# A change to a kernel

A Trainium2 kernel in raw Bass. Each change is traced through the code before it is run; then its result is given, and at the end why.

## The inputs

From the reference program:

~~~python
D_MODEL = 1024
BATCH = 1
SEQ = 256
DEPTH = 1
D_MIX = D_MODEL
ATTN_WIDTH = D_MIX // 2
CONV_WIDTH = D_MIX - ATTN_WIDTH
N_HEADS = 8
HEAD_DIM = ATTN_WIDTH // N_HEADS
CONV_KERNEL = 31
MOBA_BLOCK = 256
MOBA_TOPK = 3
Q_CHUNK = 64
ROPE_THETA = 10000.0
D_FF = -(-8 * D_MODEL // (3 * 256)) * 256
EPS = 1e-6
D_IN = 3 * ATTN_WIDTH + 2 * CONV_WIDTH
DEPTH_2 = 2
CHUNK = 64
HEAD_DIM_2 = 64
D_FF_2 = 2816
Q_BLOCK = 128
DSA_Q_BLOCK = 32
A_HEADS = D_MODEL // (4 * HEAD_DIM_2)
A_VDIM = 2 * HEAD_DIM_2
B_HEADS = D_MODEL // (2 * HEAD_DIM_2)
IDX_HEADS = 8
IDX_DIM = 32
TOPK_MAX = 256
C_HEADS = D_MODEL // HEAD_DIM_2
C_LEFT_CHUNKS = 8
MAX_REL = 256
REL_TABLE = MAX_REL + CHUNK
MIX_WIDTH = A_HEADS * A_VDIM + B_HEADS * HEAD_DIM_2
EVEN_SIZES = (2 * A_HEADS * HEAD_DIM_2, 2 * A_HEADS * HEAD_DIM_2, A_HEADS * A_VDIM,
              B_HEADS * HEAD_DIM_2, B_HEADS * HEAD_DIM_2, B_HEADS * HEAD_DIM_2,
              IDX_HEADS * IDX_DIM, IDX_DIM, IDX_HEADS)
def setup_inputs(seed=0):
    out = dict(first_inputs(seed))
    for name, value in second_inputs(seed + 1).items():
        if name != "x":
            out[name + "_2"] = value
    return out
def setup_inputs(seed=0):
    import zlib
    import numpy as np
    out = dict(_drawn_inputs(seed))
    spreads = {}
    factors = {'q_norm_g': 7.378,
     'k_norm_g': 6.8,
     'even_subln_2': 64.0,
     'odd_rel_bias_2': 4.661,
     'glu_b': 2.872,
     'conv_ln_g': 3.061,
     'norm2_g': 3.788,
     'norm_g_2': 3.266}
    for name, (base, spread) in spreads.items():
        noise = np.random.default_rng([zlib.crc32(name.encode()), seed]).standard_normal(out[name].shape)
        drawn = base * np.exp(spread * noise) if base else spread * noise
        out[name] = __import__('jax').numpy.asarray(drawn.astype(out[name].dtype))
    for name, factor in factors.items():
        out[name] = (out[name] * factor).astype(out[name].dtype)
    return out
~~~

## The kernel

This version passes the check below. Parts that the changes do not touch are left out, as marked.

~~~python
import math
from contextlib import ExitStack
import numpy as np
import concourse.bass as bass
from concourse import mybir
F32 = mybir.dt.float32
F32R = mybir.dt.float32r
ALU = mybir.AluOpType
ACT = mybir.ActivationFunctionType
AX = mybir.AxisListType
P = 128
S = 256
T = S // P
# ... lines 14 to 47 left out
def build(nc, a, out, phases):
    stack = ExitStack()
    with stack:
        def sb(name, shape, dt=F32):
# ... lines 52 to 75 left out
        psum = stack.enter_context(nc.psum_tensor("psum", [P, 8, 512], F32))
        bank = [psum[:, i, :] for i in range(8)]
        def wv(at, *shape):
            n = int(np.prod(shape))
            v = ws[:, at:at + n]
            if len(shape) == 1:
                return v
            names = "abcd"[:len(shape)]
            return v.rearrange(f"p ({' '.join(names)}) -> p {' '.join(names)}",
                               **{c: s for c, s in zip(names, shape)})
        xn = wv(0, T, D)
        junk = wv(5120, 2, D)
        f_s = wv(3072, 2, 512)
        f_p = wv(4096, 2, 512)
        f_b = wv(2048, 2, 2, S)
        yg = wv(7168, T, D)
        p_rows, w_rows = wv(9216, P)[0:a["param_rows"].shape[0], :], wv(9344, P)[0:4 * TAPS, :]
        lam_in, qk_g = wv(9472, 256), wv(9728, 2, 64)
        g_line, ones = wv(7168, D)[0:1, :], wv(8192, P)[0:1, :]
        qsq = wv(2304, 512)
        s_buf, p_buf, pt_buf = wv(0, 2, 384), wv(768, 2, 384), wv(1536, 2, 384)
# ... lines 97 to 100 left out
        def attention_plan(heads, q, k, v, o, mask, h0, bias=False):
            return dict(heads=heads, q=q, k=k, v=v, o=o, mask=mask, h0=h0, bias=bias, scale=1.0 if bias else 0.125,
# ... lines 103 to 109 left out
        h0 = 0
        for ph in phases:
            if ph["kind"] != "mix":
                continue
            if ph["which"] == "first":
                k, q, v = wv(6008, 4, S), wv(7032, 4, S), wv(8056, T, HW)
                V = dict(hpad=wv(2816, 4, S + TAPS - 1), acc=wv(3960, 4, S), sig=wv(0, 4, S), product=wv(4984, 2, 2, S), z=wv(2816, 4, S),
                         sq=g_row.rearrange("p (c s) -> p c s", c=4), o=[wv(7032 + 512 * g, T, 256) for g in range(2)],
                         t1=g_row[:, 0:512], t2=g_row[:, 512:1024], qr=g_pre.rearrange("p (b t n) -> p b t n", b=2, t=T),
                         diag=wv(9080, 8, P))
                V["L"] = attention_plan(8, lambda h, q=q: heads64(q, h), lambda h, k=k: heads64(k, h),
                                        lambda h, kt, v=v: v[:, kt, 64 * h:64 * h + wide4(h)],
                                        lambda h, t: bank[6 + h // 4][:, 256 * t + 64 * (h % 4):256 * t + 64 * (h % 4) + wide4(h)],
                                        table_mask(masks[:, 128:256], masks[:, 0:256]), h0)
                h0 += 8
                w = a["w_in"][0]
                glu = lambda i: [(w, 3 * HW + HW * (1 - c) + UC * i, UC, (("glu_g", "glu_a")[c], i)) for c in range(2)]
                keys = lambda i: (w, HW + UC * i, UC, ("rope", 64, k[:, 2 * i:2 * i + 2, :], 1))
                queries = lambda i: (w, UC * i, UC, ("rope", 64, q[:, 2 * i:2 * i + 2, :], 0))
                val = lambda i: (w, 2 * HW + UC * i, UC, ("v", v[:, :, UC * i:UC * (i + 1)]))
                ph["units"] = glu(0) + glu(1) + [keys(0), queries(0), keys(1), val(0), queries(1), val(1)]
                ph["bank"] = [0, 1] * 5
                def row_scale(h, t):
                    at = root_at(2 * (h // 4) + 1) + 4 * t + h % 4
                    return st[:, at:at + 1]
                V["L"]["row_scale"] = row_scale
                ph["w_out"] = a["w_out"][0]
            elif ph["which"] == "even":
                bq, bk, aq, ak = (wv(2560 + 1024 * i, 4, S) for i in range(4))
                av, bv = wv(6656, T, HW), wv(7680, T, HW)
                iq, ik = wv(8704, 2, S), wv(9216, S)
                sel = wv(9472, 384)
                V = dict(iq=iq, ik=ik, ikz=wv(2560, 4, S), rel=wv(7680, 2, 384), sel=sel, iw=wv(9856, T, 8),
                         oa=[wv(4608 + 512 * g, T, 256) for g in range(2)], oa1=[wv(5632 + 512 * g, T, 256) for g in range(2)],
                         ob=[wv(2560 + 512 * g, T, 256) for g in range(2)],
                         t1=g_row[:, 0:512], t2=g_row[:, 512:1024], qr=g_pre.rearrange("p (b t n) -> p b t n", b=2, t=T))
                V["L"] = attention_plan(
                    16, lambda h: heads64((aq, bq)[h // 8], h % 8), lambda h: heads64((ak, bk)[h // 8], h % 8),
                    lambda h, kt: (av[:, kt, 128 * (h // 2):128 * (h // 2) + 128] if h < 8
                                   else bv[:, kt, 64 * h - 512:64 * h - 512 + wide4(h)]),
                    lambda h, t: (bank[6 + h % 2][:, 256 * t + 128 * (h // 2 % 2):256 * t + 128 * (h // 2 % 2) + 128] if h < 8
# ... lines 151 to 158 stand in the diff
                b_qk, a_qk = (wv(2560 + 2048 * i, 2, 4, S) for i in range(2))
                def turned(c0, qk, i):
                    tile_rows = lambda t: qk[:, :, 2 * i:2 * i + 2, t * P:(t + 1) * P].rearrange("p u c s -> p c u s")
                    return [(w, c0 + HW * t + UC * i, UC, ("rope", 64, tile_rows(t), t)) for t in range(T)]
                val = lambda c0, dst, i: [(w, c0 + UC * i, UC, ("v", dst[:, :, UC * i:UC * (i + 1)]))]
                ph["units"] = ([(w, 6 * HW, IC, ("rope", 32, iq, None)), (w, 6 * HW + IC, IC, ("tail", 32, ik, None))]
                               + turned(0, a_qk, 0) + val(2 * HW, av, 0) + turned(0, a_qk, 1) + val(2 * HW, av, 1)
                               + turned(at, b_qk, 0) + val(at + 2 * HW, bv, 0) + turned(at, b_qk, 1) + val(at + 2 * HW, bv, 1))
                ph["bank"] = [1, 1, 0, 3] + [j % 2 for j in range(10)]
                ph["pairs"] = [2, 5, 8, 11]
                ph["w_out"] = a["even_w_out_2"][0]
            else:
                q, k, v = wv(2304, 8, S), wv(4352, 8, S), wv(6400, T, D)
                bias = wv(8448, 4, 256)
                V = dict(bias=bias, q=q, k=k, v=v, part=masks[:, :].rearrange("p (a s) -> p a s", a=2))
                def reversed_bias(h, t):
                    n = P * (t + 1)
                    b = bias[:, h % 4, 0:n]
                    return bass.AP(b.tensor, b.offset + n - 1, [list(b.ap[0]), [-1, n]])
                V["L"] = attention_plan(16, lambda h: heads64(q, h), lambda h: heads64(k, h),
                                        lambda h, kt: v[:, kt, 64 * h:64 * h + wide4(h)],
                                        lambda h, t: bank[6 + h // 4 % 2][:, 256 * t + 64 * (h % 4):256 * t + 64 * (h % 4) + wide4(h)],
                                        reversed_bias, h0, bias=True)
                V["L"].update(s_bank=lambda h: bank[4 - h % 2], scaled=0)
                h0 += 16
                w = a["odd_w_in_2"][0]
                ph["bank"] = [0, 2, 1, 3]
                ph["pairs"] = [0, 2]
                ph["units"] = ([(w, 2 * D + UC * i, UC, ("v", v[:, i % 2, HW * (i // 2):HW * (i // 2 + 1)].rearrange("p (a s) -> p a s", a=2)))
                                for i in range(4)]
                               + [(w, D * kind + UC * i, UC, ("c",)) for i in range(4) for kind in range(2)])
                ph["w_out"] = a["odd_w_out_2"][0]
            ph["views"] = V
        raw_in = [sem(f"raw_in{i}") for i in range(RAWS)]
        half_in = sem("half_in")
        half_hi = sem("half_hi")
# ... lines 195 to 242 left out
        bank_free = [sem(f"bank_free{i}") for i in range(4)]
        roped = sem("roped")
        rope_T = sem("rope_T")
        rope_kept = sem("rope_kept")
# ... lines 247 to 260 left out
        nmax_ok = sem("nmax_ok")
# ... lines 262 to 283 left out
        for ph in phases:
# ... lines 285 to 289 left out
            elif ph["kind"] == "mix":
                ph["r0"] = n_rope
# ... lines 292 to 294 left out
                ph["left"] = []
                for j, u in enumerate(ph["units"]):
                    widths[n_units + j] = u[2]
                    if ph["which"] == "odd" and j >= 4:
                        continue
                    b = ph["bank"][j]
                    uses[b] += 1
                    ph["left"].append(uses[b])
                n_units += len(ph["units"]) + 4
            ph["after"] = n_units
            ph["lo0"] = n_lo
            if ph.get("take") in ("add", "post"):
                ph["x0"] = n_x
                n_x += 2 * T
            n_lo += {"edge": 2 * T * (ph.get("g") is not None), "ffn": 0, "mix": 4}[ph["kind"]]
            n_rstd += {"edge": T * (ph.get("take") == "post") + T * (ph.get("g") is not None), "ffn": 0,
                       "mix": {"first": 5, "even": 2}.get(ph.get("which"), 0)}[ph["kind"]]
            ph["rstd"] = n_rstd
        N_UNITS = n_units
        for ph, following in zip(phases, phases[1:]):
            ph["xb"] = (0, 2) if following["kind"] == "ffn" else (6, 4)
            if ph["kind"] == "edge":
                following["edge"] = ph
                ph["lend"] = following.get("which") == "even"
            else:
                ph["next"], following["early"] = following, ph["kind"] == "ffn"
        GLU_B, DW_B, LN_G, LN_B = 0, 8, 12, 16
        PARTS = CHUNKS + 1
        WIDE = CHUNKS - 3
        def col_src(w, c0, nc_=UC):
            return w.rearrange("(k p) n -> p k n", p=P)[:, :, bass.ds(c0, nc_)]
        def row_src(w, r0):
            return w[bass.ds(r0, UC), :].rearrange("(r p) n -> p r n", p=P)
        def raw_view(n, w, by_rows=False):
            v = raw[:, n % RAWS, 0:KT * w]
            return v.rearrange("p (r n) -> p r n", r=2) if by_rows else v.rearrange("p (k n) -> p k n", k=KT)
        def halves_of(b):
            v = psum[:, b:b + 2, :]
            return v[:, :, 0:S], v[:, :, S:2 * S]
# ... lines 334 to 340 stand in the diff
        ACT_CT, ACT_PE, DVE_PE = 1, 3, 2
        SINGLES = 11
        PE_TAPS = {ACT_PE: range(20, TAPS), DVE_PE: range(28, TAPS)}
        PIECES = [(ct, tap, min(tap + 4, TAPS)) for ct in (ACT_PE, DVE_PE) for tap in range(PE_TAPS[ct].start, TAPS, 4)]
        DVE_TAPS = ([(tap, 0) for tap in range(11)]
                    + [(tap + 11 * (ct == 0), ct) for tap in range(TAPS - 11) for ct in (2, 0)]
                    + [(tap, 2) for tap in range(TAPS - 11, PE_TAPS[DVE_PE].start)])
        block = stack.enter_context(nc.Block())
        @block.sync
        def _(sp):
            def load(n, src, width=UC, by_rows=False, turn=0):
                if n >= RAWS:
                    sp.wait_ge(lo_done, n - RAWS + 1 + SLOTS * turn)
                sp.dma_start(raw_view(n, width, by_rows), src).then_inc(raw_in[n % RAWS], 16)
            for t in range(T):
                sp.dma_start(x_sb[:, t, :], a["x"][0, t * P:(t + 1) * P, :]).then_inc(x_in[t], 16)
            for ph in phases:
                n = ph["n0"]
                if ph["kind"] == "mix":
                    for w, c0, width, _ in ph["units"]:
                        if n == 0:
                            src = col_src(w, c0)
                            sp.dma_start(raw_view(0, UC)[:, 0:KT // 2, :], src[:, 0:KT // 2, :]).then_inc(half_in, 16)
                            sp.dma_start(raw_view(0, UC)[:, KT // 2:KT, :], src[:, KT // 2:KT, :]).then_inc(raw_in[0], 16)
                        else:
                            load(n, col_src(w, c0, width), width)
                        n += 1
                    for r in range(4):
                        load(n, row_src(ph["w_out"], r * UC), by_rows=True)
                        n += 1
                elif ph["kind"] == "ffn":
                    load(n, col_src(ph["wg"], 0))
                    load(n + 1, col_src(ph["wu"], 0))
                    with sp.Fori(0, CHUNKS // 2) as i:
                        for j in range(2):
                            m = n + 2 + 3 * j
# ... lines 377 to 383 left out
        def _(act):
# ... lines 385 to 543 left out
            def keep_rope(role, b):
# ... lines 545 to 552 left out
                nc.scalar.activation(role[2], src, ACT.Copy).then_inc(rope_kept, 1)
            def keep_unit(ph, j):
                act.wait_ge(*item_done(ph, j))
                b = ph["bank"][j]
                nc.scalar.activation(ph["units"][j][3][1], bank[b][:, :].rearrange("p (a s) -> p a s", a=2), ACT.Copy)\
                    .then_inc(bank_free[b], 1)
            def keep_pt(L, h):
                act.wait_ge(pt_done, L["h0"] + h + 1)
                if h >= 2:
                    act.wait_ge(o_done, L["h0"] + h - 1)
                nc.scalar.activation(pt_buf[:, h % 2, :], bank[5][:, 0:384], ACT.Copy).then_inc(pt_kept, 1)
            def exps(L, h):
                act.wait_ge(nmax_ok, L["h0"] + h + 1)
                if h >= 2:
                    act.wait_ge(pt_done, L["h0"] + h - 1)
# ... lines 568 to 571 left out
            def mix_first(ph):
# ... lines 573 to 575 left out
                def gate(j):
# ... lines 577 to 582 left out
                    ins.then_inc(bank_free[b], 1)
                def taps(n):
                    for tap in range(made[0], made[0] + n):
                        for i, ct in enumerate((ACT_CT, ACT_PE)):
# ... lines 587 to 590 left out
                            if at == 0:
                                act.wait_ge(bank_free[1], ph["left"][1 + 2 * i])
# ... lines 593 to 656 left out
                group_hi(0, 6)
# ... lines 658 to 663 left out
                group_hi(1, 7)
# ... lines 665 to 678 left out
            def mix_even(ph):
                V, n0 = ph["views"], ph["n0"]
                L, units, r0 = V["L"], ph["units"], ph["r0"]
                def kept(u):
                    r = seen.get(id(rope_T), 0) - r0
# ... lines 684 to 689 left out
                def squares(g):
                    act.wait_ge(diff_ok, g + 1)
                    for t in range(T):
                        for q in range(2):
                            i = 32 + 4 * g + 2 * t + q
                            one = slice(q * P, (q + 1) * P)
                            nc.scalar.activation(V["oa1"][g][:, t, one], V["oa"][g][:, t, one], ACT.Square, scale=P ** -0.5,
# ... lines 697 to 700 left out
                act.wait_ge(rope_kept, r0 + 2)
# ... lines 702 to 707 left out
                keep_unit(ph, 4)
                kept(3)
                relu(2)
                relu(3)
                relu(4)
                relu(5)
                relu(6)
                relu(7)
                split_to(n0 + 10)
                exps(L, 0)
                kept(5)
                keep_pt(L, 0)
                exps(L, 1)
                split_to(n0 + 11)
                keep_pt(L, 1)
                exps(L, 2)
                kept(6)
                keep_unit(ph, 7)
                keep_pt(L, 2)
                exps(L, 3)
                split_to(n0 + 12)
                keep_pt(L, 3)
                exps(L, 4)
                keep_pt(L, 4)
                exps(L, 5)
                split_to(n0 + 13)
                keep_pt(L, 5)
                exps(L, 6)
                kept(8)
                keep_pt(L, 6)
                exps(L, 7)
                keep_pt(L, 7)
                squares(0)
                split_to(n0 + 14)
                kept(9)
                act.wait_ge(idx_added, 16)
# ... lines 744 to 750 stand in the diff
                kept(11)
                keep_pt(L, 9)
                exps(L, 10)
                split_to(n0 + 16)
                kept(12)
                keep_pt(L, 10)
                exps(L, 11)
                split_to(n0 + 17)
                keep_unit(ph, 13)
                group_hi(1, 7)
                keep_pt(L, 11)
                exps(L, 12)
                keep_pt(L, 12)
                exps(L, 13)
                split_to(n0 + 18)
                exps(L, 14)
                group_hi(2, 6)
                keep_pt(L, 13)
                exps(L, 15)
                keep_pt(L, 14)
                split_to(n0 + 19)
                keep_pt(L, 15)
                split_to(n0 + 20)
                group_hi(3, 7)
            def group_hi(g, b, L=None):
                if L:
                    act.wait_ge(o_done, L["h0"] + 4 * g + 4)
                else:
                    act.wait_ge(o_T, nx(o_T))
                if g < 2:
                    nc.scalar.activation(f_hi[:, g, :], bank[b][:, :], ACT.Copy).then_inc(t_hi_ok, 1)
                else:
                    nc.scalar.activation(t_hi[:, 2 * g:2 * g + 2, :], bank[b].rearrange("p (a s) -> p a s", a=2), ACT.Copy).then_inc(t_hi_ok, 1)
            def mix_odd(ph):
                V, n0 = ph["views"], ph["n0"]
                L = V["L"]
# ... lines 787 to 793 left out
                for i in range(16):
# ... lines 795 to 804 left out
                    if i >= 8 and i % 4 == 0:
                        group_hi(i // 4 - 2, 6 + i // 4 % 2, L)
# ... lines 807 to 812 left out
                group_hi(2, 6, L)
# ... lines 814 to 819 left out
                group_hi(3, 7, L)
# ... lines 821 to 833 left out
        def _(pool):
# ... lines 835 to 864 left out
            def pad(L, h):
                if h >= 2:
                    pool.wait_ge(s_done, L["h0"] + h - 1)
                nc.gpsimd.tensor_scalar(L["qz"][h % 2], L["q2"](h), st[:, 60 + h % 2:61 + h % 2], None, ALU.mult).then_inc(qz_ok, 1)
            for ph in phases:
# ... lines 870 to 898 left out
                        cols = tap_col.rearrange("p (k c) -> p k c", c=4)
                        for p in range(built[0], built[0] + n):
                            if p >= 2:
                                pool.wait_ge(piece_done, p - 1)
                            ct, lo, hi = PIECES[p]
                            shape = [P, hi - lo, P]
                            nc.gpsimd.tensor_tensor(V["diag"][:, 4 * (p % 2):4 * (p % 2) + hi - lo, :],
                                                    ident[:, :].unsqueeze(1).broadcast_to(shape),
                                                    cols[:, lo:hi, ct:ct + 1].broadcast_to(shape), ALU.mult).then_inc(diag_made, 1)
                        built[0] += n
                    def root(r):
                        inv_root(st[:, root_at(r):root_at(r) + 8])
                    pool.wait_ge(ident_in, 16)
                    pool.wait_ge(params_ok, 2)
                    pool.wait_ge(setup_done, 1)
                    build(2)
                    add(10)
                    root(0)
                    add(3)
                    root(1)
                    add(3)
                    root(2)
                    add(7)
                    root(3)
                    add(5)
                    build(1)
                    add(2)
                    build(1)
                    pool.wait_ge(rope_T, 4)
                    pool.dma_start(g_pre[:, :], pres[0]["g"].partition_broadcast(P)).then_inc(gpre_in, 16)
                    inv_root(st[:, 10:12])
                    if posts:
                        pool.dma_start(g_row[:, :], posts[0]["row"].partition_broadcast(P)).then_inc(grow_in, 16)
                elif ph["kind"] == "mix" and ph["which"] == "even":
                    V, L, r0 = ph["views"], ph["views"]["L"], ph["r0"]
                    pool.wait_ge(rope_kept, r0 + 2)
# ... lines 935 to 943 stand in the diff
                            inv_root(st[:, 36:40])
                        if h == 13:
                            pool.wait_ge(rope_T, r0 + 10)
                            next_rows(True)
                elif ph["kind"] == "mix":
                    bias, L = ph["views"]["bias"], ph["views"]["L"]
                    nc.gpsimd.memset(bias[0:64, :, 0:64], NEG).then_inc(bias_set, 1)
                    pool.wait_ge(bias_set, 1)
                    for h in range(16):
                        if h >= 4:
                            pool.wait_ge(nmax_ok, L["h0"] + h - 3)
                        row = a["odd_rel_bias_2"][0, h, 0:1]
                        for half in range(2):
                            n = 256 - 64 * (1 - half)
                            pool.dma_start(bias[64 * half:64 * half + 64, h % 4, 256 - n:256],
                                           bass.AP(row.tensor, row.offset, [[1, 64], [1, n]])).then_inc(bias_in[h % 4], 16)
        @block.tensor
        def _(pe):
            seen = {}
            def nx(s, k=1):
                seen[id(s)] = seen.get(id(s), 0) + k
                return seen[id(s)]
            def three(o, lh, ll, rh, rl, start, stop):
                nc.tensor.matmul(o, lh, rh, start=start, stop=False)
                nc.tensor.matmul(o, lh, rl, start=False, stop=False)
                return nc.tensor.matmul(o, ll, rh, start=False, stop=stop)
            def w_cols(n, width=UC):
                v = [w[:, n % SLOTS, 0:KT * width].rearrange("p (k n) -> p k n", k=KT) for w in (w_hi, w_lo)]
                return v
            fresh = [0]
            def by_channels(n, b, turn=0):
                pe.wait_ge(lo_done, n + 1 + turn * SLOTS)
                wh, wl = w_cols(n)
                for c in range(2):
                    for k in range(KT):
                        mm = three(bank[b][:, c * S:(c + 1) * S], wh[:, k, c * P:(c + 1) * P], wl[:, k, c * P:(c + 1) * P],
# ... lines 980 to 1202 left out
            def first_four(ph, b0, b1, width=UC, then=None):
                n0 = ph["n0"]
                for j in range(4):
                    if ph["left"][j] > ph["bank"][0:j + 1].count(ph["bank"][j]):
                        pe.wait_ge(bank_free[ph["bank"][j]], ph["left"][j] - ph["bank"][0:j + 1].count(ph["bank"][j]))
# ... lines 1208 to 1213 left out
            def head_scores(L, h):
                if h:
                    pe.wait_ge(nmax_ok, L["h0"] + h)
                q, k = L["q"](h), L["k"](h)
                if "qz" in L:
                    pe.wait_ge(qz_ok, L["z0"] + h + 1)
                    q, k = L["qz"][h % 2], L["k2"](h)
                nc.tensor.matmul(bank[4][:, 0:128], q[:, 0:128], k[:, 0:128], start=True, stop=True)
                nc.tensor.matmul(bank[4][:, 128:384], q[:, 128:256], k[:, 0:256], start=True, stop=True).then_inc(s_done, 1)
            def pair_scores(L, h):
                if h:
                    pe.wait_ge(nmax_ok, L["h0"] + h)
                for lo, hi in ((0, P), (P, P + S)):
                    for c in range(2):
                        q, k, o = L["q"](h + c), L["k"](h + c), L["s_bank"](h + c)
                        t = lo // P
                        mm = nc.tensor.matmul(o[:, lo:hi], q[:, t * P:(t + 1) * P], k[:, 0:hi - lo], start=True, stop=True)
                        if t:
                            mm.then_inc(s_done, 1)
            def head_turn(L, h):
                if "scaled" in L:
                    pe.wait_ge(p_scaled, L["scaled"] + h + 1)
                else:
                    pe.wait_ge(p_done, 2 * (L["h0"] + h + 1))
                if h:
                    pe.wait_ge(pt_kept, L["h0"] + h)
# ... lines 1240 to 1242 left out
            def head_values(L, h):
                pe.wait_ge(pt_kept, L["h0"] + h + 1)
# ... lines 1245 to 1249 left out
            def pair_values(L, h, v, out):
                pe.wait_ge(pt_kept, L["h0"] + h + 2)
                for kt in range(2):
                    for c in range(2):
                        mm = nc.tensor.matmul(out[64 * c:64 * c + 64, P * kt:S], v[:, kt, 64 * (h + c):64 * (h + c) + 64],
                                              pt_buf[:, c, 2 * P * kt:2 * P * kt + S - P * kt], start=kt == 0, stop=kt == 1)
                        if kt:
                            mm.then_inc(o_done, 1)
            def group_turn(o, b):
                pe.wait_ge(o_ready, nx(o_ready))
                for t in range(T):
                    for c in range(2):
                        mm = nc.tensor.transpose(bank[b][:, c * S + t * P:c * S + (t + 1) * P], o[:, t, c * P:(c + 1) * P], ident[:, :])
                mm.then_inc(o_T, 1)
            def group_rows(ph, lo0, u, t, rs=range(2)):
                pe.wait_ge(t_lo_ok, lo0 + u + 1)
                if u < 2:
                    part = lambda f: lambda r, t: f[:, u, r * S + t * P:r * S + (t + 1) * P]
                    hi, lo = part(f_hi), part(f_lo)
                else:
                    part = lambda f: lambda r, t: f[:, 2 * u + r, t * P:(t + 1) * P]
                    hi, lo = part(t_hi), part(t_lo)
                by_rows(ph["n0"] + len(ph["units"]) + u, hi, lo, first=u == 0, last=u == 3, tiles=(t,), rs=rs)
            def mix_even(ph):
                V, n0, r0 = ph["views"], ph["n0"], ph["r0"]
                L, units, left = V["L"], ph["units"], ph["left"]
                lo0 = seen[id(t_lo_ok)]
                def tile(u, t):
                    b = ph["bank"][u]
                    if t == 0:
                        pe.wait_ge(bank_free[b], left[u] - 1)
                    first = [v for v in (u, u - 1) if v in ph["pairs"]]
                    if first:
                        mm = by_tokens_pair(n0 + first[0], b, u - first[0], ks=range(4 * t, 4 * t + 4))
                    else:
                        mm = by_tokens_tile(n0 + u, b, t)
                    if t:
                        mm.then_inc(*((pair_half, 1) if u in ph["pairs"] else (unit_used, 2 if first else 1)))
# ... lines 1288 to 1295 stand in the diff
                    if h == 0:
                        pe.wait_ge(rope_kept, r0 + 2)
                    if h < 4:
                        pe.wait_ge(ikz_first if h < 2 else ikz_ok, h % 2 + 1)
                    if h >= 2:
                        pe.wait_ge(idx_relu, h - 1)
                    q, k = V["iq"][:, h // 4, :], V["ikz"][:, h % 4, :]
                    o = bank[4 + h % 2]
                    nc.tensor.matmul(o[:, 0:128], q[:, 0:128], k[:, 0:128], start=True, stop=True)
                    nc.tensor.matmul(o[:, 128:384], q[:, 128:256], k, start=True, stop=True).then_inc(idx_done, 1)
# ... lines 1306 to 1314 stand in the diff
                    if h % 4 == 0:
                        u = (4, 7, 10, 13)[h // 4]
                        pe.wait_ge(bank_free[ph["bank"][u]], left[u])
                    if h == 4:
                        pe.wait_ge(halves_out, 1)
                    if h == 8:
                        pe.wait_ge(halves_out, 2)
                    if h == 12:
                        pe.wait_ge(t_lo_ok, lo0 + 2)
                    head_values(L, h)
                def rows(u, t, rs=range(2)):
                    group_rows(ph, lo0, u, t, rs)
                first_four(ph, (1, 2), (0, 3), IC, lambda: turned(0))
                turned(1)
                turned_after = {0: 2, 1: 3, 5: 5, 7: 6, 11: 8, 13: 9, 17: 11, 18: 12}
                begun = {**{4 + h: h for h in range(8)}, **{7 + h: h for h in range(8, 13)}}
                for i in range(20):
                    tile(4 + i // 2, i % 2)
                    if i in turned_after:
                        turned(turned_after[i])
                    if i < 4:
# ... lines 1336 to 1345 stand in the diff
                    if i - 2 in begun:
                        values(begun[i - 2])
# ... lines 1348 to 1354 stand in the diff
                scores(14)
# ... lines 1356 to 1362 stand in the diff
                values(13)
                pe.wait_ge(rope_kept, r0 + 10)
                rows(0, 1, (0,))
                turn(15)
                values(14)
                rows(0, 1, (1,))
                values(15)
                rows(2, 0, (0,))
                group_turn(V["ob"][1], 7)
                rows(2, 0, (1,))
                rows(3, 0)
                rows(1, 1)
                rows(2, 1)
                rows(3, 1, (0,))
                turn_x(ph["next"], 0)
                rows(3, 1, (1,))
                nx(t_lo_ok, 4)
            def mix_odd(ph):
                V, n0 = ph["views"], ph["n0"]
                L = V["L"]
                first_four(ph, (0, 2), (1, 3))
                lo0 = seen[id(t_lo_ok)]
                def half(i):
                    n, b, g, kind, c = half_of(ph, i)
                    pe.wait_ge(lo_done, n + 1)
                    if i < 3:
                        pe.wait_ge(bank_free[b], ph["left"][ph["bank"].index(b)])
                    else:
                        pe.wait_ge(qk_kept, i - 2)
                    by_channels_half(n, b, c).then_inc(unit_used if c else first_half_done, 1)
                def scores(h):
                    if h == 0:
                        pe.wait_ge(bank_free[3], ph["left"][3])
                    pe.wait_ge(qk_kept, h + 2)
                    pair_scores(L, h)
                def values(h):
                    if h >= 8 and h % 4 == 0:
                        pe.wait_ge(t_lo_ok, lo0 + h // 4 - 1)
                    at = h % 4 // 2 * S
                    pair_values(L, h, V["v"], bank[6 + h // 4 % 2][:, at:at + S])
                def turn(h):
# ... lines 1404 to 1406 left out
                for i in range(16):
                    half(i)
                    if i >= 2 and i % 2 == 0:
                        scores(i - 2)
# ... lines 1411 to 1415 left out
                scores(14)
# ... lines 1417 to 1423 left out
                pe.wait_ge(nmax_ok, L["h0"] + 16)
# ... lines 1425 to 1436 left out
            def mix_first(ph):
                V, n0, left = ph["views"], ph["n0"], ph["left"]
# ... lines 1439 to 1442 left out
                for j in range(2, 4):
                    if j == 2:
                        pe.wait_ge(params_ok, 2)
                    pe.wait_ge(bank_free[j - 2], left[j] - 1)
                    by_channels(n0 + j, ph["bank"][j])
                lo0 = seen[id(t_lo_ok)]
                def tile(u, t):
                    b = ph["bank"][u]
                    if t == 0:
                        pe.wait_ge(bank_free[b], left[u] - 1)
# ... lines 1453 to 1455 left out
                def turned(u):
                    r = seen.get(id(roped), 0)
                    if r >= 1:
                        pe.wait_ge(rope_kept, r)
                    turn_rope(V, units[u][3], 7)
                def scores(h):
                    pe.wait_ge(rope_kept, 2 if h < 4 else 4)
                    head_scores(L, h)
                def turn(h):
                    head_turn(L, h)
                def values(h):
                    if h % 4 == 0:
                        u = (7, 9)[h // 4]
                        pe.wait_ge(bank_free[ph["bank"][u]], left[u])
                    head_values(L, h)
                def conv(p):
                    pe.wait_ge(diag_made, p + 1)
                    pe.wait_ge(bank_free[1], left[3])
# ... lines 1474 to 1481 left out
                for i in range(16):
# ... lines 1483 to 1488 left out
                    if i == 13:
                        group_turn(V["o"][0], 6)
                    if 7 <= i < 15:
                        scores(i - 7)
# ... lines 1493 to 1496 left out
                pe.wait_ge(bank_free[0], left[8])
                pe.wait_ge(bank_free[1], left[9])
# ... lines 1499 to 1501 left out
                group_turn(V["o"][1], 7)
                pe.wait_ge(conv_ok, 2)
                pe.wait_ge(side_ok, 1)
                pe.wait_ge(nmax_ok, L["h0"] + 8)
# ... lines 1506 to 1538 left out
        def _(dve):
# ... lines 1540 to 1765 left out
            def rope_parts(ph, j, tab):
# ... lines 1767 to 1786 left out
                nc.vector.tensor_tensor(s_[:, :, :, hd:dim], x[:, :, :, 0:hd], sin[:, :, :, hd:dim], ALU.mult)\
                    .then_inc(bank_free[b], 1)
                dve.wait_ge(bank_free[b], ph["left"][j])
# ... lines 1790 to 1800 left out
            def maxima(L, h):
                dve.wait_ge(s_done, L["h0"] + h + 1)
                if h >= 2:
                    dve.wait_ge(p_done, 2 * (L["h0"] + h - 1))
                if L["bias"]:
                    dve.wait_ge(bias_in[h % 4], 32 * (h // 4 + 1))
                s = L["s_bank"](h) if "s_bank" in L else bank[4]
# ... lines 1808 to 1813 left out
                ins.then_inc(nmax_ok, 1)
            def scaled(L, h):
                dve.wait_ge(p_done, 2 * (L["h0"] + h + 1))
# ... lines 1817 to 1821 left out
            def inverse_sums(L, lo, hi):
                dve.wait_ge(o_done, L["h0"] + hi)
# ... lines 1824 to 1826 left out
            def mix_first(ph):
# ... lines 1828 to 1849 left out
                def glu(j):
                    b, i = ph["bank"][j], ph["units"][j][3][1]
                    dve.wait_ge(unit_used, n0 + j + 1)
                    dve.wait_ge(bank_free[b - 1], ph["left"][j - 1])
                    for c in range(2):
# ... lines 1855 to 1858 left out
                        ins.then_inc(bank_free[b] if c else glu_ok, 1)
                    dve.wait_ge(bank_free[b], ph["left"][j])
# ... lines 1861 to 1923 left out
                group_lo(0, 6)
# ... lines 1925 to 1933 left out
                group_lo(1, 7)
# ... lines 1935 to 1974 left out
            def group_lo(g, b):
                dve.wait_ge(t_hi_ok, nx(t_hi_ok))
                if g < 2:
                    nc.vector.tensor_tensor(f_lo[:, g, :], bank[b][:, :], f_hi[:, g, :].bitcast(F32), ALU.subtract).then_inc(t_lo_ok, 1)
                else:
                    ks = slice(2 * g, 2 * g + 2)
                    nc.vector.tensor_tensor(t_lo[:, ks, :], bank[b].rearrange("p (a s) -> p a s", a=2), t_hi[:, ks, :].bitcast(F32),
                                            ALU.subtract).then_inc(t_lo_ok, 1)
            def mix_even(ph):
                V, n0 = ph["views"], ph["n0"]
                L = V["L"]
                oa = [v.rearrange("p t (q d) -> p (t q) d", d=P) for v in V["oa"]]
# ... lines 1987 to 1994 left out
                def halves(g):
                    rs = inverse_sums(L, 4 * g, 4 * g + 4).rearrange("p (q c t) -> p q c t", c=2, t=T)
                    link(nc.vector.tensor_scalar(rs[:, :, 1, :], rs[:, :, 1, :], st[:, 24:25], None, ALU.mult))
                    for c in range(2):
                        ins = nc.vector.tensor_tensor(
                            (V["oa"], V["oa1"])[c][g].rearrange("p t (q d) -> p t q d", d=P),
# ... lines 2001 to 2003 left out
                def difference(g):
                    dve.wait_ge(halves_out, g + 1)
                    nc.vector.tensor_tensor(V["oa"][g], V["oa"][g], V["oa1"][g], ALU.subtract).then_inc(diff_ok, 1)
# ... lines 2007 to 2010 left out
                def head_scale(g):
                    dve.wait_ge(rstd_ready, nx(rstd_ready))
                    link(nc.vector.scalar_tensor_tensor(out=oa[g], in0=oa[g], scalar=1.0 - LAMBDA_INIT,
                                                        in1=st[:, 32 + 4 * g:36 + 4 * g].unsqueeze(2).broadcast_to([P, 4, P]),
                                                        op0=ALU.mult, op1=ALU.mult))
                    nc.vector.tensor_tensor(oa[g], oa[g], subln[:, :].unsqueeze(1).broadcast_to([P, 4, P]), ALU.mult).then_inc(o_ready, 1)
# ... lines 2017 to 2030 left out
                add_index(V, 4)
                add_index(V, 5)
                rope_of(5)
                add_index(V, 6)
                add_index(V, 7)
                dve.wait_ge(idx_added, 16)
                maxima(L, 0)
                take(2)
                maxima(L, 1)
                rope_of(6)
                maxima(L, 2)
                split_to(n0 + 10)
                take(1)
                maxima(L, 3)
                take(2)
                maxima(L, 4)
                split_to(n0 + 11)
                take(1)
                maxima(L, 5)
                halves(0)
                maxima(L, 6)
                rope_of(8)
                take(1)
                maxima(L, 7)
                difference(0)
                rope_of(9)
                split_to(n0 + 12)
                split_to(n0 + 13)
                halves(1)
                head_norm(0)
                take(1)
                sel = V["sel"]
                link(nc.vector.tensor_scalar(sel, sel, TAKEN / 2, -NEG, ALU.is_le, ALU.mult))
                link(nc.vector.tensor_scalar(sel, sel, NEG, None, ALU.add))
                head_scale(0)
                maxima(L, 8)
                difference(1)
# ... lines 2068 to 2074 stand in the diff
                maxima(L, 11)
                head_scale(1)
                split_to(n0 + 15)
                maxima(L, 12)
                group_lo(1, 7)
                split_to(n0 + 16)
                maxima(L, 13)
                group_out(L, 2, V["ob"][0], 6)
                maxima(L, 14)
                split_to(n0 + 17)
                maxima(L, 15)
                group_lo(2, 6)
                split_to(n0 + 19)
                group_out(L, 3, V["ob"][1], 7)
                group_lo(3, 7)
                split_to(n0 + 20)
            def mix_odd(ph):
                V, n0 = ph["views"], ph["n0"]
                L = V["L"]
                def whole(i):
                    n, b, g, kind, c = half_of(ph, i)
                    dve.wait_ge(qk_part, i + 1)
                    nc.vector.scalar_tensor_tensor(out=V["qk"[kind]][:, 2 * g + c, :], in0=bank[b][:, 0:S], scalar=1.0 if kind else 0.125,
                                                   in1=V["part"][:, i % 2, :], op0=ALU.mult, op1=ALU.add).then_inc(qk_kept, 1)
                split_to(n0 + 7)
                whole(0)
                split_to(n0 + 8)
                whole(1)
                dve.wait_ge(bias_set, 1)
                for i in range(2, 16):
                    whole(i)
                    maxima(L, i - 2)
                    if i >= 8 and i % 4 == 0:
                        group_lo(i // 4 - 2, 6 + i // 4 % 2)
                    due = {2: 8, 4: 9, 5: 10, 7: 11, 9: 12, 11: 13, 13: 14, 14: 15}
                    if i in due:
                        split_half(n0 + due[i], 0)
# ... lines 2112 to 2114 left out
                group_lo(2, 6)
# ... lines 2116 to 2121 left out
                group_lo(3, 7)
# ... lines 2123 to 2159 left out
    def edge(take, g, row=None, scale=None):
# ... lines 2161 to 2169 left out
def kernel(**inputs):
# ... lines 2171 to 2175 left out
    given.update(host_tables())
# ... lines 2177 to 2185 left out
~~~

## The check

Each version is built for the chip and then run in the instruction-level simulator with its race detector on. The run must end, and the outputs must be finite and agree with the reference within bounds. A version can fail by a data race, a semaphore race, a deadlock, NaN or inf, wrong values, a read of memory that it has not written, or a refusal by the build. The simulator fills memory that was never written with NaN and refuses most reads of bytes that still belong to an earlier tile. The race detector takes semaphore waits and drains, with what follows from them, as order. Queue order serves between TensorE's matmuls and transposes, except in the row-tile case below; on another engine it does not order a compute instruction's write after an earlier compute instruction's read, whatever the distance. It also counts as data races, when nothing orders them, two engines on one PSUM bank and 32-partition quadrant, reads included; two matmuls from different row tiles of one tiling mode into one bank and quadrant; and two Pool instructions in which different Q7 cores both read or both write the same 16 partitions, the cores being counted from each operand's start partition. A wait on an engine's compute instruction covers its earlier compute instructions. Most reads of SBUF or PSUM bytes last written under another tensor's name are refused, padding included.

## Change 1, to the kernel above

~~~diff
--- before.py
+++ after.py
@@ -151,8 +151,7 @@
                                   else bank[4 + h // 4][:, 256 * t + 64 * (h % 4):256 * t + 64 * (h % 4) + wide4(h)]),
                     lambda h, t: (table_mask(masks[:, 384:512], masks[:, 256:512]) if h < 8
                                   else table_mask(sel[:, 0:128], sel[:, 128:384]))(h, t), h0)
-                V["L"].update(qz=(wv(2304, S), wv(9872, S)), q2=lambda h: (aq, bq)[h // 8][:, h % 8 // 2, :],
-                              k2=lambda h: (ak, bk)[h // 8][:, h % 8 // 2, :], z0=0)
+                V["L"].update(s_bank=lambda h: bank[4 - h % 2])
                 h0 += 16
                 w = a["even_w_in_2"][0]
                 at = 3 * HW
@@ -334,7 +333,7 @@
         def item_done(ph, j):
             return (pair_half, ph["half_at"][j]) if j in ph["half_at"] else (unit_used, ph["n0"] + j + 1)
         def rope_bank(r):
-            return 6 + r % 2 if r < 4 else 2 + r % 2
+            return 6 + r % 2 if r < 4 else 2
         def half_of(ph, i):
             g, kind, c = i // 4, i % 2, i % 4 // 2
             return ph["n0"] + 4 + 2 * g + kind, i % 3, g, kind, c
@@ -744,7 +743,7 @@
                 keep_unit(ph, 10)
                 split_to(n0 + 15)
                 exps(L, 8)
-                group_hi(0, 3)
+                group_hi(0, 2)
                 keep_pt(L, 8)
                 exps(L, 9)
                 squares(1)
@@ -935,9 +934,6 @@
                     for j in range(2, 4):
                         nc.gpsimd.tensor_scalar(V["ikz"][:, j, :], V["ik"], st[:, 56 + j:57 + j], None, ALU.mult).then_inc(ikz_ok, 1)
                     for h in range(16):
-                        if h % 4 == 0:
-                            pool.wait_ge(rope_kept, r0 + 4 + h // 2)
-                        pad(L, h)
                         if h == 9:
                             inv_root(st[:, 32:36])
                         if h == 12:
@@ -1288,8 +1284,8 @@
                 def turned(u):
                     r = seen.get(id(roped), 0) - r0
                     if r >= 2:
-                        pe.wait_ge(rope_kept, r0 + r - 1)
-                    if r == 9:
+                        pe.wait_ge(rope_kept, r0 + r - (r < 5))
+                    if r == 8:
                         pe.wait_ge(t_lo_ok, lo0 + 1)
                     turn_rope(V, units[u][3], rope_bank(r))
                 def index(h):
@@ -1306,9 +1302,10 @@
                 def scores(h):
                     if h == 0:
                         pe.wait_ge(idx_relu, 8)
+                        pe.wait_ge(bank_free[3], left[3])
                     if h % 4 == 0:
                         pe.wait_ge(rope_kept, r0 + 4 + h // 2)
-                    head_scores(L, h)
+                    pair_scores(L, h)
                 def turn(h):
                     head_turn(L, h)
                 def values(h):
@@ -1336,10 +1333,11 @@
                         index(2 * i)
                         index(2 * i + 1)
                     if i == 16:
-                        group_turn(V["oa"][0], 3)
+                        pe.wait_ge(rope_kept, r0 + 8)
+                        group_turn(V["oa"][0], 2)
                     if i == 19:
                         group_turn(V["oa"][1], 7)
-                    if i in begun:
+                    if i in begun and begun[i] % 2 == 0:
                         scores(begun[i])
                     if i - 1 in begun:
                         turn(begun[i - 1])
@@ -1348,7 +1346,6 @@
                 for u in (12, 13):
                     pe.wait_ge(bank_free[ph["bank"][u]], left[u])
                 rows(0, 0, (0,))
-                scores(13)
                 turn(12)
                 values(11)
                 rows(0, 0, (1,))
@@ -1356,7 +1353,6 @@
                 values(12)
                 rows(1, 0, (0,))
                 group_turn(V["ob"][0], 6)
-                scores(15)
                 turn(13)
                 rows(1, 0, (1,))
                 turn(14)
@@ -2068,7 +2064,7 @@
                 maxima(L, 9)
                 rope_of(11)
                 split_to(n0 + 14)
-                group_lo(0, 3)
+                group_lo(0, 2)
                 maxima(L, 10)
                 head_norm(1)
                 rope_of(12)
~~~

### Trace

1. The hunks in the diff's order.
 - Even-phase plan: `qz`, `q2`, `k2` and `z0` go; `s_bank=lambda h: bank[4 - h % 2]` arrives. Even heads score in bank 4, odd heads in bank 3.
 - `rope_bank`: for r >= 4 always bank 2 (before, 2 and 3 in turn).
 - ACT: `group_hi(0, 2)` instead of bank 3.
 - Pool: the `rope_kept` wait and `pad(L, h)` leave the 16-trip loop.
 - PE `turned`: the wait becomes `r0 + r - (r < 5)`; the `t_lo_ok` wait moves from r == 9 to r == 8.
 - PE `scores`: new wait on `bank_free[3]`, `left[3]`; `pair_scores` replaces `head_scores`.
 - PE loop: `group_turn(V["oa"][0], 2)` behind `rope_kept, r0 + 8`; scores only for even heads.
 - PE tail: `scores(13)` and `scores(15)` go.
 - DVE: `group_lo(0, 2)`.

2. Pair coverage. `begun` is {4:0 … 11:7, 15:8 … 19:12}. Even entries fall at i = 4, 6, 8, 10, 15, 17, 19 for heads 0, 2, 4, 6, 8, 10, 12; `scores(14)` remains in the tail. Each call makes h and h+1 and increments `s_done` twice, so there are 16 increments. With h0 = 8, head 0 gives 9 and head 1 gives 10, matching `dve.wait_ge(s_done, L["h0"] + h + 1)`.

3. Operands. `L["q"](h)` is `heads64(...)`, 64 partitions per head, the form the odd phase also feeds to `pair_scores`. Could two row tiles hit one bank and quadrant? Even heads go only to bank 4 and odd heads only to bank 3, so the concurrent pair is in different banks. The Trainium skill's PSUM page makes the collision a matter of bank and quadrant. Within one head, t = 0 and t = 1 share a row tile, where TensorE order serves.

4. Could DVE read bank 4 while the pair is still writing? `maxima(0)` starts after head 0's second matmul; what remains is head 1 in bank 3. `maxima(1)` waits for the second increment. Rewriting: `scores(2)` waits `nmax_ok >= h0 + 2`, so both banks have been read. A middle trip, `scores(10)` at i = 17, waits h0 + 10; the last, `scores(14)`, waits h0 + 14. Closed.

5. Bank 3's earlier tenant: `ph["bank"]` is [1, 1, 0, 3] followed by 0/1 alternation, so unit 3 is its only unit. `rope_parts` puts `.then_inc(bank_free[b], 1)` on the multiply that reads it, and `scores(0)` waits `bank_free[3], left[3]`. Bank 4's earlier index scores are closed by `pe.wait_ge(idx_relu, 8)`.

6. Bank 2 for ropes. Turn order: r = 0, 1 before the loop, r = 2, 3 at i = 0, 1, then r = 4 at i = 5, 5 at 7, 6 at 11, 7 at 13, 8 at 17, 9 at 18. r = 4 is the first in bank 2 and waits r0 + 3. r = 5 waits r0 + 5, so r = 4 has been copied out; r = 7 waits r0 + 7. At i = 16 `group_turn` waits r0 + 8, past r = 7. r = 8 waits `t_lo_ok, lo0 + 1`, after both `group_hi(0, 2)` and `group_lo(0, 2)` have read; r = 9 waits r0 + 9. `kept`'s body is left out, so its use of `rope_bank` is not visible.

7. Do the tighter rope waits stop PE?
 - r = 5 at i = 7 needs `kept(5)`, which ACT issues before `keep_pt(0)`; `turn(1)` at i = 6 already waited `pt_kept` h0 + 1.
 - r = 6 needs `kept(6)`, before `keep_pt(2)`, already required by `turn(3)` at i = 8.
 - r = 7 needs `kept(8)`, before `keep_pt(6)`, already required by `turn(7)` at i = 12.
 - The i = 16 wait repeats what `scores(8)` asked at i = 15.
 None adds a new obligation.

8. The moved `t_lo_ok` wait, now at i = 17. `group_lo(0, 2)` sits behind DVE `maxima(9)`, `rope_of(11)` and `split_to(n0 + 14)`. Head 9's scores were issued at i = 15; unit 11's tiles end at i = 15. ACT reaches `group_hi(0, 2)` through `split_to(n0 + 15)` and `exps(8)`; the latter needs `pt_done` h0 + 7, turned at i = 12 or earlier. The weight split could wait for a slot, but unit 12 finishes in `tile(12, 1)` at i = 17, before `turned(11)`. Waiting for unit 13 (i = 19) would already have blocked the old wait at i = 18. So nothing later on PE is needed.

9. r = 9 at i = 18 needs `kept(11)`, which follows `keep_pt(8)`, `exps(9)` and `squares(1)`. `turn(8)` is at i = 16 and head 9 is scored. `rope_of(12)` follows `maxima(10)`, scored at i = 17, and `head_norm(1)`. No cycle.

10. Tail. `scores(12)` at i = 19 needs maxima 10 and 11, both scored at i = 17. `scores(14)` needs `maxima(13)`, behind `group_lo(1, 7)`, whose `group_turn(V["oa"][1], 7)` stands earlier in i = 19. `turn(13)` and `turn(15)` use heads already scored. It runs out.

11. Output projection against bank 3. `rows(0, 0, ...)` waits for units 12 and 13 in banks 0 and 1, so t = 1 should be banks 2 and 3; `by_rows` is left out. `rows(0, 1, (0,))` follows `rope_kept, r0 + 10`, fitting bank 2. `rows(0, 1, (1,))`, for bank 3, follows `turn(15)`, whose `p_done` 2*(h0 + 16) comes from `exps(15)`, itself behind `nmax_ok` h0 + 16. Thus `maxima(15)` has finished with bank 3. The half-to-bank mapping itself is unseen.

12. Removed Pool waits: `rope_kept` r0 + 4 … r0 + 10 and `s_done`. `next_rows(True)` keeps `pool.wait_ge(rope_T, r0 + 10)`, covering the PE reads of `qr` and the DVE rope work; r = 9 follows heads 10 and 11 on PE, so `s_done` h0 + 12 is implied as well.

13. Do the `inv_root` calls at h = 9 and 12 lose their order? `kept(9)` follows `squares(0)` on ACT, so the loop's `rope_kept` wait did cover the squares. It did not cover DVE's `head_norm(0)`, which comes after `rope_of(9)`. In the first mix `root(...)` also runs with no printed wait directly before it. This points to a wait inside `inv_root`, though its body and `head_norm`'s are left out.

14. Data: removing the padding leaves a 64-row product of the same head, as the first mix uses it, with the plan's 0.125 scale. `qz` memory is no longer read, and the `qz_ok` wait went with `head_scores`. Heads h and h+1 lie in the same unit of four, so the `h % 4 == 0` rope wait covers the pair.

15. Weighing: no printed line yields a fault. The riskiest new access is bank 3 shared by odd scores and the output rows, closed by `turn(15)` before `rows(0, 1, (1,))`; next is bank 2 between ropes and group 0, closed by `t_lo_ok` at r == 8. Residual doubt lies in the unseen `by_rows` and `inv_root`. The forecast is a pass, with a data race as the likeliest alternative.

Verdict before the run: it passes the check (chance of passing: 82 in 100).

### Result

The version failed with a data race.

~~~text
PsumBankConflict: PSUM bank conflict (core 0): PE WRITE(psum) and the earlier DVE READ(psum) both use PSUM bank 3, partitions 0-31, and nothing orders them: the earlier instruction is DVE instruction #569 and engine PE is only synchronized with DVE instructions through #565.
Prior Instruction I-9422 : DVE TENSOR_TENSOR_REDUCE_ADD_MIN out=[dt.float32@ws_set+512:[[10128, 128], [1, 256]], dt.float32@st_set+111:[[160, 128], [1, 1]]] in=[dt.float32@psum_set+1664:[[4096, 128], [1, 256]], dt.float32@ws_set+9600:[[10128, 128], [1, 256]], 300000000000000000000000000000000000000, -0.125] isa_opcode=174 verify=True op_name=TENSOR_TENSOR_REDUCE_ADD_MIN rd1_en=True subdim=0 shape=CustomDveShape.TTSS imm2=0.0 row=2 perf_max=0 stateful=False 
Current Instruction I-5477 :  PE Matmult out=[dt.float32@psum_set+1536:[[4096, 128], [1, 512]]] in=[dt.float32r@w_hi_set+8704:[[12288, 128], [1, 512]], dt.float32r@f_hi_set+128:[[1024, 128], [1, 128]]] start_tensor_calc=True stop_tensor_calc=False tile_size=(128, 128) tile_position=(0, 0) 
~~~

## Trying a fix

PE write I-5477 starts at `psum` 1536, bank 3, columns 0 to 511. Its moving operand, `f_hi` at 128, is group 0, r = 0, t = 1, so it belongs to `rows(0, 1, (0,))`; `rs` selects the contraction half, and the left-out `by_rows` likely fills banks 2 and 3 for each. The DVE read I-9422 starts at 1664, column 128 of bank 3, with mask `ws` 9600 = `sel` + 128: an odd head's second tile. Before these rows, `turn(14)` proves only `nmax_ok` h0 + 15, so head 15 is open; `turn(15)` comes one call too late. Change 1's `s_bank` put head 15 there. A repair must order PE after `maxima(15)` before its first bank-3 row. Waiting for `nmax_ok` h0 + 16 supplies that without moving `turn(15)`.

~~~diff
--- before.py
+++ after.py
@@ -1359,4 +1359,5 @@
                 values(13)
                 pe.wait_ge(rope_kept, r0 + 10)
+                pe.wait_ge(nmax_ok, L["h0"] + 16)
                 rows(0, 1, (0,))
                 turn(15)
~~~

The wait covers every score read of bank 3 before either t = 1 row half starts. It should not block: `scores(14)` already issued head 15, and `maxima(15)` needs `exps(13)` and `split_to(n0 + 17)`, both free of the later rows; ACT passed `split_to(n0 + 18)` before `exps(14)`. Remaining risk is a fault hidden behind this one, perhaps in left-out Pool code that lost the padding waits. A pass is likely. Chance of passing: 88 in 100.

The patched version passed the check.

The run confirms that waiting for `nmax_ok` h0 + 16 before `rows(0, 1, (0,))` removes the race without a deadlock; the patched version was not run on a chip. The patch cures the fault and gives up the overlap of these rows with `maxima(15)`. The cause's "moving operand" is wrong: `f_hi` with 128 columns is stationary, `w_hi` with 512 moves. The bank mapping was a guess at the left-out `by_rows`.

## Why change 1 failed

The deciding rule, in the check and the Trainium skill's PSUM page, is bank × quadrant. Before the change all the even phase's head scores lay in bank 4, and bank 3's late tenant was a rope, closed by `pe.wait_ge(rope_kept, r0 + 10)`. A chip would be harmed too: a TensorE write beside a VectorE read there raises `PSUM_COLLISION`, and the starting matmul can overwrite unread scores.

The trace in hindsight. Step 11 went wrong: "`rows(0, 1, (1,))`, for bank 3, follows `turn(15)`". It took `rs` for a choice of output bank, called that mapping unseen, and step 15 still used it as the closing line.

The printed code shows that r indexes the contraction. `row_src` splits the weight's rows with `"(r p) n -> p r n"`, and `group_rows` picks the stationary block with `r * S + t * P`. Each r thus contributes to every output column, so r = 0 already has to write both banks of the token tile.

A printed parallel also pointed there: `mix_odd` puts odd heads' scores in bank 3 with the same `s_bank` and has `pe.wait_ge(nmax_ok, L["h0"] + 16)` in its tail, while the changed even phase had none. The patched version has the same wait.

The pair coverage of step 2 and the bank 3 handover of step 5 hold.

To carry over. When scores move into a PSUM bank that a later accumulation also uses, find the first matmul that writes that bank, settling whether a split index is contraction or output, and check that the waits before it, directly or through another engine, order it after the last reader.
